# A change to a kernel

A Trainium2 kernel in Tile. Each change is traced through the code before it is run; then its result is given, and at the end why.

## The inputs

From the reference program:

~~~python
D_MODEL = 1024
BATCH = 1
SEQ = 256
DEPTH = 2
N_A_LAYERS = DEPTH // 2
N_B_LAYERS = DEPTH - N_A_LAYERS
D_FF = 2816
MOBA_HEADS = 16
MOBA_HEAD_DIM = D_MODEL // MOBA_HEADS
MOBA_BLOCK = 256
MOBA_TOPK = 3
MOBA_Q_CHUNK = 64
REL_BUCKETS = 32
REL_MAX_DIST = 128
MLA_HEADS = 16
MLA_Q_LORA = 384
MLA_KV_LORA = 256
MLA_NOPE = 64
MLA_ROPE = 32
MLA_V = 64
MLA_QK = MLA_NOPE + MLA_ROPE
ATTN_Q_BLOCK = 128
ROPE_BASE = 10000.0
EPS = 1e-6
NEG = -1e30
kernel_name = "yoco_moba_mla_macaron_adaln"
_drawn_inputs = setup_inputs
def setup_inputs(seed: int = 0) -> dict:
    key = jax.random.key(seed)
    ks = iter(jax.random.split(key, 32))
    D, F = D_MODEL, D_FF
    NA, NB = N_A_LAYERS, N_B_LAYERS
    def nrm(shape, fan_in, mult=1.0):
        return jax.random.normal(next(ks), shape, jnp.float32) * (mult * fan_in ** -0.5)
    def gain(shape):
        return 1.0 + 0.02 * jax.random.normal(next(ks), shape, jnp.float32)
    def small(shape, s=0.02):
        return s * jax.random.normal(next(ks), shape, jnp.float32)
    x = jax.random.normal(next(ks), (BATCH, SEQ, D), jnp.float32)
    c = jax.random.normal(next(ks), (BATCH, D), jnp.float32)
    offsets = jax.random.randint(next(ks), (BATCH,), 0, 1024, dtype=jnp.int32)
    positions = offsets[:, None] + jnp.arange(SEQ, dtype=jnp.int32)[None, :]
    return {
        "x": x,
        "c": c,
        "positions": positions,
        "ada_w": nrm((DEPTH, D, 9 * D), D, 0.5),
        "ada_b": small((DEPTH, 9 * D)),
        "norm_g": gain((DEPTH, 3, D)),
        "ffn_w_gate": nrm((DEPTH, 2, D, F), D),
        "ffn_w_up": nrm((DEPTH, 2, D, F), D),
        "ffn_w_down": nrm((DEPTH, 2, F, D), F),
        "rel_bias": small((REL_BUCKETS, MOBA_HEADS), 0.5),
        "moba_w_qkv": nrm((NA, D, 3 * MOBA_HEADS * MOBA_HEAD_DIM), D),
        "moba_q_g": gain((NA, MOBA_HEAD_DIM)),
        "moba_k_g": gain((NA, MOBA_HEAD_DIM)),
        "moba_w_o": nrm((NA, MOBA_HEADS * MOBA_HEAD_DIM, D), MOBA_HEADS * MOBA_HEAD_DIM),
        "kv_ada_w": nrm((D, 2 * D), D, 0.5),
        "kv_ada_b": small((2 * D,)),
        "kv_norm_g": gain((D,)),
        "w_dkv": nrm((D, MLA_KV_LORA + MLA_ROPE), D),
        "kv_a_norm_g": gain((MLA_KV_LORA,)),
        "w_uk": nrm((MLA_KV_LORA, MLA_HEADS * MLA_NOPE), MLA_KV_LORA),
        "w_uv": nrm((MLA_KV_LORA, MLA_HEADS * MLA_V), MLA_KV_LORA),
        "mla_k_g": gain((MLA_QK,)),
        "mla_w_dq": nrm((NB, D, MLA_Q_LORA), D),
        "mla_q_a_norm_g": gain((NB, MLA_Q_LORA)),
        "mla_w_uq": nrm((NB, MLA_Q_LORA, MLA_HEADS * MLA_QK), MLA_Q_LORA),
        "mla_q_g": gain((NB, MLA_QK)),
        "mla_w_o": nrm((NB, MLA_HEADS * MLA_V, D), MLA_HEADS * MLA_V),
    }
def setup_inputs(seed=0):
    import zlib
    import numpy as np
    out = dict(_drawn_inputs(seed))
    spreads = {}
    factors = {'ada_b': 2.707,
     'norm_g': 8.0,
     'moba_q_g': 8.0,
     'moba_k_g': 8.0,
     'kv_ada_b': 8.0,
     'kv_norm_g': 8.0,
     'kv_a_norm_g': 22.368,
     'mla_k_g': 23.12,
     'mla_q_a_norm_g': 8.0,
     'mla_q_g': 8.0}
    for name, (base, spread) in spreads.items():
        noise = np.random.default_rng([zlib.crc32(name.encode()), seed]).standard_normal(out[name].shape)
        drawn = base * np.exp(spread * noise) if base else spread * noise
        out[name] = __import__('jax').numpy.asarray(drawn.astype(out[name].dtype))
    for name, factor in factors.items():
        out[name] = (out[name] * factor).astype(out[name].dtype)
    return out
~~~

## The kernel

This version passes the check below. Parts that the changes do not touch are left out, as marked.

~~~python
import bisect
import heapq
import math
import random
from contextlib import ExitStack, contextmanager
import concourse.bass as bass
import concourse.tile as tile
from concourse import mybir
from concourse.masks import make_identity
from concourse._compat import with_exitstack
F32 = mybir.dt.float32
F32R = mybir.dt.float32r
BF16 = mybir.dt.bfloat16
I32 = mybir.dt.int32
AF = mybir.ActivationFunctionType
ALU = mybir.AluOpType
AX = mybir.AxisListType
PSUM = bass.MemoryType.PSUM
DRAM = bass.MemoryType.DRAM
P = 128
D = 1024
KD = D // P
S = 256
NT = S // P
F = 2816
KF = F // P
# ... lines 27 to 37 stand in the diff
FIRST_A = 1024
ADDING = 2.2
WHOLE = 2, 0, 0, 0, 0, 0, 0, 0
WARM = 9
FILL = 6
HALVES = 4
LAST = 3, 3, 3, 4.45
TURN = 5
H = 16
DH = 64
GH = 4
NG = H // GH
QL = 384
KVL = 256
RO = 32
HR = RO // 2
QK = 96
EPS = 1e-6
NEG = -1e30
NB = 32
# ... lines 58 to 85 left out
NK = KD * len(NORMS)
# ... lines 87 to 94 left out
def down_tiles(wd, steps, first, pairs, before):
    k, j = 0 if first else 2 * pairs, first + 2 * before
    for step in steps.split():
# ... lines 98 to 103 left out
def weight_tiles():
    for layer in range(2):
        for idx in range(2):
            wg, wu, wd = (("ffn_w_" + n, (layer, idx)) for n in ("gate", "up", "down"))
# ... lines 108 to 112 left out
            for f0 in range(FB if (layer, idx) != (0, 0) else B1 * P, F, S):
                for w in (wg, wu):
                    yield [(*w, f0)], 0, KD, min(S, F - f0)
                for _ in range(EARLY.get((layer, idx), {}).get(f0 // P + 2, 0)):
                    yield [(*wd, 0), (*wd, 512)], pair, 2, 512
                    pair += 2
            if (layer, idx) in STEPS:
                yield from down_tiles(wd, *[x[layer, idx] for x in (STEPS, PAIRED, PAIRS, BEFORE)])
# ... lines 121 to 146 left out
def lay_out(v):
    import numpy as np
    def tiled(w, kt):
        return w.reshape(kt, P, -1).transpose(1, 0, 2).reshape(-1)
    out = {"w": np.concatenate([
        tiled(np.concatenate([v[n][at][k0 * P:(k0 + kt) * P, c:c + cols] for n, at, c in parts], axis=1), kt)
        for parts, k0, kt, cols in weight_tiles()])}
    out["first"] = np.stack([v["ffn_w_" + n][0, 0, :, :B1 * P].reshape(KD, P, B1, P) for n in ("gate", "up")], axis=3)
    first = out["first"].reshape(KD, P, -1)
    out["first"] = np.concatenate([first[:, :, :FIRST_A].reshape(KD, -1), first[:, :, FIRST_A:].reshape(KD, -1)], axis=1)
    mats, cols, gates = [], np.zeros((P, 3, NK), np.float32), []
    for key, i in vectors():
# ... lines 159 to 166 left out
        else:
            c0 = NORMS.index(key) * KD
            cols[:, i, c0:c0 + KD] = b.reshape(KD, P).T
    gains = np.concatenate([v["norm_g"].reshape(6 * KD, P), v["kv_norm_g"].reshape(KD, P)])
    cols[:, 2] = gains.T
    c0 = NORMS.index((0, 0)) * KD
    out["near"] = np.concatenate([*[cols[:, i, c0:c0 + KD] for i in range(3)], v["c"].reshape(KD, P).T], axis=1)
# ... lines 174 to 180 left out
    out.update(ada=np.stack(mats), gates=np.concatenate(gates, axis=1), cols=np.concatenate([cols.reshape(P, -1), *more], axis=1))
# ... lines 182 to 187 left out
    return out
def bcast_row(ap, n, parts=P):
    return bass.AP(tensor=ap.tensor, offset=ap.offset, ap=[[0, parts], [1, n]])
WAKE = 100.0
BEGIN = {"PE": 740.0, "DVE": 820.0, "Activation": 740.0, "Pool": 740.0, "SP": 740.0}
FIRST_BYTE = 2300.0
PER_DMA = 50.0
SWITCH = 240.0
FROM_SHORT = 100.0
COLD = 4050.0
SETTLED = 14e3
FROM_NARROW = 5.2
TABLE = 1280.0
RATE = 330.0
FIRST_RATE = 409.5
FETCH = 19.0e3, 1250.0
FLIGHT = 8
HELD = 40e3
SOON = 600.0
# ... lines 207 to 212 stand in the diff
          (256.1, 4785), (286.18, 5435), (286.18, 5586), (286.18, 5792), (286.18, 5823), (286.18, 5869),
          (304.51, 6503), (297.63, 6565), (736.8, 25), (739.27, 45), (714.14, 80), (740.46, 105),
          (706.51, 216), (716.01, 233), (740.23, 326), (739.32, 470), (716.01, 613), (710.81, 652),
          (715.4, 690), (714.8, 974), (714.48, 1024), (739.4, 1111), (740.98, 1283), (714.48, 2144),
          (740.78, 2329), (768.3, 3678), (764.58, 3707), (780.82, 3771), (780.3, 3806), (691.62, 49179),
          (698.17, 95681), (706.04, 8876), (691.62, 8800), (691.62, 58621), (708.86, 51700), (704.47, 62287),
          (699.78, 50763), (712.42, 19487), (695.63, 22013), (715.14, 78796), (706.87, 57827),
          (709.7, 31537), (709.7, 59483), (709.46, 24293), (740.7, 68415), (740.37, 82308), (740.37, 94376),
          (743.3, 74160), (781.13, 61465), (811.88, 12545), (817.97, 81033), (818.88, 99701), (847.89, 5229),
          (848.2, 9745), (834.33, 10820), (846.71, 12792), (843.2, 16302), (849.45, 65274), (847.61, 74260),
          (843.84, 94964), (850.4, 40802), (843.74, 20747), (856.76, 78357), (847.55, 91862),
          (851.25, 94329), (841.89, 8946), (864.09, 27043), (873.33, 67171), (871.93, 67209),
          (923.47, 14765), (913.98, 46026), (908.15, 76061), (917.58, 7857), (931.73, 9518), (933.82, 81928),
          (916.28, 86272), (915.55, 99286), (919.2, 20280), (922.09, 95450), (919.94, 20364),
          (935.63, 39843), (930.65, 652), (934.33, 34680), (840.84, 36900), (708.86, 53708), (801.54, 3876),
          (830.26, 79151), (743.3, 30768), (709.71, 97589))
ENGINES = ("PE", "DVE", "Activation", "Pool", "SP")
def elements(ap):
    return math.prod(c for _, c in ap.ap[1:])
def duration(i, aps):
    kind, e = type(i).__name__, i.engine.name
    n = max([elements(x) for x in aps] or [0])
    if kind == "InstDMACopy":
        return (700.0 if e == "Pool" else 330.0), 0.0
    if e == "PE":
        if kind != "InstMatmult":
            return 12.0, 12.0
        cols, dt = elements(aps[-1]), i.ins[0].dtype
        if i.is_transpose:
            c = 109.0
        elif dt == F32R:
            c = max(256, cols) / 2.4 + 13.3
        elif dt == F32:
            c = 2 * max(112.0, cols / 1.2 + 2.5)
            if DH in (aps[-1].ap[0][1], aps[0].ap[0][1]):
                c /= 2
        else:
            c = max(29.3, cols / 2.4)
        return c, c + 165.0
    psum = any(x.tensor.space == PSUM for x in aps)
    if e == "DVE":
        if kind == "InstTensorScalarPtr":
            full = len([x for x in aps if elements(x) == n]) > 2
            d = 205.0 + (1.05 if full else 0.54) * n if n > 8 else 155.0
            if aps[-1].tensor.dtype == mybir.dt.bfloat16 and n > 8:
                d = 267.0 + 0.42 * n
            elif len(aps) > 3 and not full:
                d = 267.0 + 1.05 * n if n > 8 else d
        elif kind == "InstTensorCopy":
            d = 150.0 + (1.045 if psum else 0.53) * n
        elif kind == "InstMemset":
# ... lines 264 to 267 left out
    if e == "Activation":
        d = (165.0 if psum else 195.0) + 0.845 * n + 95.0 * (len(aps) - 2) + 15.0 * (len(i.outs) > 1)
        return (d - 110.0, d - 95.0) if len(aps) > 3 and len(i.outs) > 1 else (d - 110.0, d)
    if e == "Pool":
# ... lines 272 to 277 left out
class Order:
    def __init__(self, nc, tc, rank, held, late, anchor):
        self.tc, self.rank, self.held = tc, rank, held
        self.tiles = {t.name: t for t in tc.info.tiles}
        self.ins, self.pre, self.aps = [], [], []
        self.uses, self.opened, self.halves = {}, {}, 0
        closed, seen, masks = [], {}, {}
        for i in nc.cur_bb.bb.instructions:
            kind = type(i).__name__
            if kind == "BassTilePoolBoundary":
                if i.op == "release":
                    closed.append(i.bass_pool_name)
                else:
                    self.opened[i.bass_pool_name] = list(closed)
            elif kind != "InstRegisterMove":
                self.add(i, seen, masks)
        n = len(self.ins)
        sums = {}
        for k, (i, aps) in enumerate(zip(self.ins, self.aps)):
            if self.pe_mode(i, aps) == "short" and elements(aps[-1]) < P:
                sums.setdefault(aps[-1].tensor.name, []).append(k)
        for ks in sums.values():
            self.pre[ks[0]] = set().union(*[self.pre[k] for k in ks]).difference(ks)
        self.eng = [i.engine.name for i in self.ins]
        self.dma = [type(i).__name__ == "InstDMACopy" for i in self.ins]
# ... lines 303 to 308 stand in the diff
        self.npre = [len(p) for p in self.pre]
        for j, p in enumerate(self.pre):
            for i in p:
                self.succ[i].append(j)
        index = {i.name: k for k, i in enumerate(self.ins)}
        for x in late:
            if x in index:
                self.after[index[anchor]].append(index[x])
                self.npre[index[x]] += 1
        self.ring, self.bufs, self.rings, self.next_tile = {}, {}, {}, {}
        self.tiles_of = [[] for _ in range(n)]
        pools = {p.name: p for p in tc.info.pools}
        for name, us in self.uses.items():
            t = self.tiles[name]
            if t.space == DRAM:
                continue
            tag = str(t.tag).rsplit("_", 1)[0]
            pool = max((p for p in pools if tag.endswith("_" + p)), key=len)
            r = self.ring[name] = pool, tag
# ... lines 328 to 340 left out
    def add(self, i, seen, masks):
        me, pre, aps = len(self.ins), set(), []
        for out, xs in ((False, i.ins), (True, i.outs)):
            for ap in [x.bass_ap for x in xs if getattr(x, "bass_ap", None) is not None]:
                aps.append(ap)
                t = self.tiles.get(ap.tensor.name)
                if t is None:
                    continue
                if t.space == DRAM:
                    p0, m = ap.offset, 1
                    p1 = p0 + sum(abs(s) * (c - 1) for s, c in ap.ap) + 1
                elif t.space == PSUM:
# ... lines 353 to 367 left out
                for j, w, q0, q1, m2 in mine:
                    if (w or out or t.space == PSUM) and j != me and q0 < p1 and p0 < q1 and m & m2:
# ... lines 370 to 376 left out
        if i.engine.name == "PE":
            half = type(i).__name__ == "InstMatmult" and (DH in (aps[0].ap[0][1], aps[-1].ap[0][1]) or aps[1].ap[-1][0] == 0)
# ... lines 379 to 381 left out
        self.ins.append(i)
        self.pre.append(pre)
        self.aps.append(aps)
    def pe_mode(self, i, aps):
        if type(i).__name__ != "InstMatmult":
# ... lines 387 to 389 left out
        if i.ins[0].dtype == F32:
            return "half" if DH in (aps[-1].ap[0][1], aps[0].ap[0][1]) else "full"
        return "wide" if i.ins[0].dtype == F32R else "short"
    def transfer(self, k):
        a, o = self.aps[k][0], self.aps[k][-1]
        run = 4 * min(x.ap[-1][1] if x.ap[-1][0] == 1 else 1 for x in (a, o))
        eff = 1.0 if run >= 1024 else 0.93 if run >= 512 else 0.5 if run >= 128 else 0.03
        if self.eng[k] == "Pool" and o.tensor.name.startswith("lo"):
            eff /= ADDING
        return 4 * elements(o) * o.ap[0][1] / (RATE * eff)
    def needs(self, pe_time):
        need = [1e12] * len(self.ins)
        for k in range(len(self.ins) - 1, -1, -1):
            then = [need[s] for s in self.succ[k]]
            then += [need[self.uses[self.next_tile[t]][0]] for t in self.tiles_of[k] if t in self.next_tile]
            d = min(then) - WAKE if then else 1e12
            d -= 2200.0 + self.transfer(k) if self.dma[k] else self.cost[k][1]
            if self.eng[k] == "PE" and not (type(self.ins[k]).__name__ == "InstMatmult" and self.ins[k].is_transpose):
                d = min(d, pe_time[k])
            need[k] = min([d] + [need[s] - 1.0 for s in self.after[k]])
            if self.ins[k].name in self.rank:
                need[k] = min(need[k], 1e6 * self.rank[self.ins[k].name] - 1e8)
        return [float(k) if e == "PE" else x for k, (x, e) in enumerate(zip(need, self.eng))]
    def place(self, need, until=1e15):
        n = len(self.ins)
        left, ready, start, done = list(self.npre), [0.0] * n, [1e15] * n, [0.0] * n
        free, order = dict(BEGIN), {e: [] for e in ENGINES}
        known, avail = {e: [] for e in ENGINES}, {e: [] for e in ENGINES}
        slots = {r: [0.0] * b for r, b in self.bufs.items()}
        at = dict.fromkeys(self.rings, 0)
        users = {t: len(self.uses[t]) for t in self.ring}
        last_use, granted, waiting, asked = {}, {}, {}, {}
# ... lines 422 to 427 stand in the diff
            old = [p for p in self.opened[r[0]] if p in in_pool]
            while slots[r] and at[r] < len(l) and l[at[r]] in asked and not any(in_pool[p] for p in old):
                t = l[at[r]]
                at[r] += 1
                s = min(slots[r])
                slots[r].remove(s)
                granted[t] = max([s] + [pool_end.get(p, 0.0) for p in old])
                got.append(t)
            for t in got:
                for k in waiting.pop(t, ()):
                    consider(k)
        def consider(k):
            r = ready[k]
            for t in self.tiles_of[k]:
                if t not in granted:
                    waiting.setdefault(t, []).append(k)
                    if t not in asked:
                        asked[t] = True
                        grant(self.ring[t])
                    return
                r = max(r, granted[t] + (WAKE if granted[t] else 0.0))
            r = ready[k] = max(r, self.held.get(self.ins[k].name, 0.0))
            heapq.heappush(known[self.eng[k]], (r, k))
        def choose(e, t):
            av = avail[e]
            if e == "PE":
# ... lines 454 to 456 left out
                if x is not first and first[2] <= t and order[e] and order[e][-1] in self.pre[first[1]]:
# ... lines 458 to 460 left out
            for r, j in known[e]:
                if r < t + min(self.cost[x[1]][0], SOON) and need[j] < x[0] - 500.0:
                    fit = [y for y in av if t + self.cost[y[1]][0] <= r + 60.0]
                    if fit:
                        return min(fit)
                    if need[j] < t + 3000.0:
                        free[e] = r
# ... lines 468 to 474 left out
        while placed < n:
            t, e = 1e15, None
            for x in ENGINES:
                if x == "SP" and len(flight) >= FLIGHT:
                    free[x] = max(free[x], flight[-FLIGHT] + 50.0)
                if avail[x] or known[x]:
                    s = free[x] if avail[x] else max(free[x], known[x][0][0])
# ... lines 482 to 486 left out
            while known[e] and known[e][0][0] <= t:
                r, k = heapq.heappop(known[e])
                avail[e].append((need[k], k, r))
            x = choose(e, t)
            if x is None:
                continue
            avail[e].remove(x)
            k = x[1]
            occ, dur = self.cost[k]
            if self.table[k] and self.table[k] != table:
                table = self.table[k]
                d = max(0.0, TABLE - (t - idle_from))
                occ, dur = occ + d, dur + d
            if e == "PE" and type(self.ins[k]).__name__ == "InstMatmult":
                now, d = self.mode[k], 0.0
                if now != mode and "half" in (now, mode):
                    d = SWITCH
                elif mode == "short" != now:
                    d = FROM_SHORT
                if now == "wide":
                    wide = -5 if occ < 130.0 else wide + 1
                    if -5 < wide <= 0:
                        d += FROM_NARROW
                if t < COLD:
                    occ, dur = 2 * occ, dur + occ
# ... lines 512 to 518 stand in the diff
                    lock = max(free["DVE"], t) + self.cost[min(at_once)[1]][0]
                d = lock - t - 150.0
                occ, dur = occ + max(d, 0.0), dur + max(d, 0.0)
            if self.dma[k]:
                was = dma_free
                dma_free = max(dma_free, t + 1700.0 if t > FIRST_BYTE else 0.0) + (self.transfer(k) * RATE / FIRST_RATE + PER_DMA if t < HELD else self.transfer(k))
                if was <= FETCH[0] < dma_free:
                    dma_free += FETCH[1]
                dur = dma_free + 800.0 - t
                if e != "Pool":
                    flight.append(t + dur)
            start[k], done[k] = t, t + dur
            free[e] = t + occ
            if e == "Activation":
                idle_from = free[e]
            order[e].append(k)
            placed += 1
            for s in self.succ[k]:
                if self.eng[s] != e or self.dma[k]:
                    r = done[k] + WAKE
                else:
                    r = t + occ if e == "PE" else done[k] + 35.0
# ... lines 541 to 548 left out
            for u in self.tiles_of[k]:
                users[u] -= 1
                last_use[u] = max(last_use.get(u, 0.0), done[k])
                r = self.ring[u]
                in_pool[r[0]] -= 1
                pool_end[r[0]] = max(pool_end.get(r[0], 0.0), done[k])
# ... lines 555 to 561 left out
        self.start, self.done = start, done
        return order, max(done)
    def trial(self, at, seed, best, need):
# ... lines 565 to 567 left out
        if kind < 0.65:
            return [x + rnd.gauss(0, by) if e != "PE" and at - back <= t < at + 300.0 and rnd.random() < few else x
                    for x, t, e in zip(need, start, self.eng)]
        new, sums = list(need), {}
        for k in pe:
            if max(at - back, SETTLED) <= start[k] < at + back:
                t = self.aps[k][-1].tensor.name
# ... lines 575 to 578 left out
    def work_out(self):
        t, pe_time, best = 0.0, [0.0] * len(self.ins), None
        for k, e in enumerate(self.eng):
            if e == "PE":
                pe_time[k] = t
                t += self.cost[k][0]
        for _ in range(ROUND_OF_ORDER):
            need = self.needs(pe_time)
            order, end = self.place(need)
            best, kept = (end, order, self.start, self.done), need
            pe_time = self.start
        for at, seed in TRIALS:
            kept = self.trial(1e3 * at, seed, best, kept)
            order, end = self.place(kept)
            best = end, order, self.start, self.done
        self.best, self.kept = best, kept
        return best
    def apply(self):
        info = mybir.DependencyInfo(mybir.DependencyClass.NoSync, mybir.DependencyReason.DATA)
        for ks in self.work_out()[1].values():
            for a, b in zip(ks, ks[1:]):
                self.tc.add_manual_dep(self.ins[b], self.ins[a].name, info, reason="order")
@with_exitstack
def trunk(ctx: ExitStack, tc: tile.TileContext, a: dict, out: bass.AP):
# ... lines 603 to 605 left out
    splitp = ctx.enter_context(tc.tile_pool(name="splitp", bufs=8))
# ... lines 607 to 609 left out
    tp = ctx.enter_context(tc.tile_pool(name="tp", bufs=2))
    sp = ctx.enter_context(tc.tile_pool(name="sp", bufs=8))
    dp = ctx.enter_context(tc.tile_pool(name="dp", bufs=1, space=DRAM))
    ps_mm = ctx.enter_context(tc.tile_pool(name="ps_mm", bufs=4, space=PSUM))
    ps_tr = ctx.enter_context(tc.tile_pool(name="ps_tr", bufs=4, space=PSUM))
# ... lines 615 to 655 left out
            yield
        for n in names:
            first_rank.setdefault(n, j)
    ident = cp.tile([P, P], F32, name="ident")
    make_identity(nc, ident)
    mhalf = cp.tile([P, 8], F32, name="mhalf")
    nc.vector.memset(mhalf, -0.5)
    xs = [cp.tile([P, D], F32, name=f"x{t}") for t in range(NT)]
    pos_f = a["positions"].rearrange("o s -> (o s)")
    all_cols = cp.tile([P, 3 * NK + NT + 4 + 2 * RO], F32, name="cols")
    near_c = cp.tile([P, 4 * KD], F32, name="near")
    near = near_c.rearrange("p (i k) -> p i k", i=4)
    places = {}
    c0 = 3 * NK
    for name, n in (("pos", NT), ("moba_q", 1), ("moba_k", 1), ("q", 1), ("q_pe", RO), ("k", 1), ("k_pe", RO)):
        places[name] = all_cols[:, c0:c0 + n]
        c0 += n
    cols = all_cols[:, :3 * NK].rearrange("p (i c) -> p i c", i=3)
    m_cols = cp.tile([P, 2, NK], F32, name="m_cols")
# ... lines 675 to 687 stand in the diff
    def col_slice(i, key, k0=0, n=KD):
        c0 = NORMS.index(key) * KD + k0
        if i == 2 and key == (0, 0):
            return near[:, 2, k0:k0 + n]
        return (m_cols if i < 2 else cols)[:, i, c0:c0 + n]
    def column(key, i, k, wt):
        c = NORMS.index(key) * KD + k
        b = near[:, i, k:k + 1] if key == (0, 0) else cols[:, i, c:c + 1]
        nc.vector.tensor_tensor_reduce(wt, wt, c_b, 1.0, b, op0=ALU.mult, op1=ALU.add,
                                       accum_out=m_cols[:, i, c:c + 1])
    def scale_col(key, k0=0, n=KD):
        s = col_slice(1, key, k0, n)
        nc.vector.scalar_tensor_tensor(s, s, 1.0, col_slice(2, key, k0, n), op0=ALU.add, op1=ALU.mult)
    mods = {}
    ready = set()
    def mod(*key):
        until(lambda: key in ready)
        return mods.get(key)
    def ada_tile(j, k):
# ... lines 707 to 718 left out
    def ada_gate(j, key, row):
# ... lines 720 to 732 left out
        t = mods[key, "g"] = modp.tile([P, D], F32, tag="gate", name=nm("gate"))
# ... lines 734 to 736 left out
    def ada_stream():
        row = 0
        for j, (key, i) in enumerate(vectors()):
# ... lines 740 to 742 left out
            elif key != (0, 0):
# ... lines 744 to 758 left out
    def seven(raw):
        b = raw.rearrange("p (k h c) -> p k h c", k=2, h=2)
        t13, t24 = [adap.tile([P, 1024], F32, tag="adaw", name=nm(x)) for x in ("t13", "t24")]
        b11 = split(raw[:, :512], 512)
        b2 = split(raw[:, 1024:], 1024)
        nc.vector.tensor_tensor(t13.rearrange("p (k c) -> p k c", k=2), b[:, :, 1, :],
                                raw[:, :1024].rearrange("p (k c) -> p k c", k=2), op=ALU.subtract)
        h13 = split(t13, 1024)
        nc.vector.tensor_tensor(t24[:, :512], t13[:, 512:], raw[:, :512], op=ALU.add)
        nc.vector.tensor_tensor(t24[:, 512:], raw[:, 1024:1536], t24[:, :512], op=ALU.subtract)
        h24 = split(t24, 1024)
        b21, b22 = [[x[:, i * 512:(i + 1) * 512] for x in b2] for i in range(2)]
        t1, t3 = [[x[:, i * 512:(i + 1) * 512] for x in h13] for i in range(2)]
        t2, t4 = [[x[:, i * 512:(i + 1) * 512] for x in h24] for i in range(2)]
        return [b11, b21, b22, t4, t1, t2, t3]
    wsrc = weight_tiles()
    wq, wpos, kept_raw = [], [0], []
    def wload():
        parts, k0, kt, cols = next(wsrc)
        cols *= len(parts)
        whole = parts[0][0] == "w_dkv"
        if whole:
            raw = splitp.tile([P, kt * cols], F32, tag=("hi", "lo")[k0 // 3 % 2], name=nm("whole"))
# ... lines 782 to 788 stand in the diff
        if kt == 2 and len(parts) == 2 and cols == 1024:
            return seven(raw)
        kept_raw[:] = kept_raw[-1:] + [(raw, k0)]
        per = max(1, 1024 // cols)
# ... lines 793 to 799 stand in the diff
    n_tiles = [sum(1 for _ in weight_tiles())]
    def ahead(n):
        while len(wq) < n and n_tiles[0]:
            n_tiles[0] -= 1
            wq.append(wload())
    def nextw(look=LOOK):
        ahead(look + 1)
        return wq.pop(0)
    def mm3(ps, lh, ll, rh, rl, start, stop):
        nc.tensor.matmul(ps, lh, rh, start=start, stop=False)
        nc.tensor.matmul(ps, lh, rl, start=False, stop=False)
        nc.tensor.matmul(ps, ll, rh, start=False, stop=stop)
        pe(3 * max(256, rh.shape[-1]) * 0.422e-3)
    def mm_tile():
        return ps_mm.tile([P, 512], F32, tag="mm", name=nm("mm"))
    def tr_tile():
        return ps_tr.tile([P, 512], F32, tag="tr", name=nm("tr"))
    def at_tile():
        return ps_tr.tile([P, 512], F32, tag="tr", name=nm("at"))
    def split_evac(hi, lo, ps):
        nc.scalar.activation(hi, ps, AF.Copy)
        return nc.vector.tensor_tensor(lo, ps, hi.bitcast(F32), op=ALU.subtract)
# ... lines 822 to 841 left out
    def modulate_cols(t, r, keys, c0, n, wait):
        y = tp.tile([P, n], F32, tag="y", name=nm("y"), bufs=4)
        nc.scalar.activation(y, xs[t][:, c0:c0 + n], AF.Copy, scale=r)
        def fin():
# ... lines 846 to 849 left out
            for i, (key, h) in enumerate(keys):
                if h[1] is None:
# ... lines 852 to 862 left out
    def modulate(xT, z, key, k0, n, on_vector=False):
# ... lines 864 to 870 left out
    def split_h(h, c0, n, z):
        ks = slice(c0 // P, (c0 + n) // P)
# ... lines 873 to 897 left out
    def resid(t, half, ps, gate, last=False, part=slice(0, 512), done=512, plus=None):
        cs = slice(half * 512 + part.start, half * 512 + part.stop)
        y = tp.tile([P, 512], F32, tag="ry", name=nm("ry"), bufs=1)[:, part]
        if plus is not None:
            nc.vector.tensor_tensor(plus, ps, plus, op=ALU.add)
            ps = plus
        nc.vector.tensor_tensor(y, ps, gate[:, cs], op=ALU.mult)
        nc.vector.tensor_tensor(xs[t][:, cs], xs[t][:, cs], y, op=ALU.add)
        if last:
            cs = slice(cs.start, min(cs.start + done, cs.stop))
            nc.sync.dma_start(out[0, t * P:(t + 1) * P, cs], xs[t][:, cs])
        if not last:
            stat(t, half, y)
# ... lines 911 to 914 left out
    def ffn(layer, idx, h, after, ada_to, start=None):
        last = (layer, idx) == (1, 1)
        pairs = PAIRS.get((layer, idx), 0)
        early = EARLY.get((layer, idx), {})
        with ExitStack() as st:
# ... lines 920 to 922 left out
            def units(f, gate, up=None):
                g = gp.tile([P, S], F32, tag="gT", name=nm("g"), bufs=2)
                if up is None:
                    gate, up = gate[:, :S], gate[:, S:]
                    nc.scalar.activation(g, gate, AF.Silu)
                else:
                    u = gp.tile([P, S], F32, tag="uT", name=nm("u"), bufs=1 if start else 2)
                    for x, ps in ((g, gate), (u, up)):
# ... lines 931 to 947 left out
            strassen = {"at": (layer, idx), "pool": gp, "j": 0}
            def left_sums(f, g1, g2):
# ... lines 950 to 956 left out
                if not early and j == 0:
                    parts = [tp.tile([P, 256], F32R, tag="y", name=nm("sums"), bufs=4) for _ in range(4)]
                    for i in range(2):
                        split_evac(parts[i], parts[i + 2], s[:, i * 256:(i + 1) * 256])
                    sums[j] = [(kslice(parts[i // 2], i % 2), kslice(parts[i // 2 + 2], i % 2)) for i in range(4)]
# ... lines 962 to 969 left out
            ada_pace(ada_to, 90.0 if last else FFN_PACE, 40.0 if start else 0.0)
            accs = {t: [] for t in range(NT)}
            parts = [[], []]
            for t in range(0 if start else NT):
                for i, pl in enumerate(parts):
                    ps = mm_tile()
                    for k in range(KD):
# ... lines 977 to 979 left out
                        if last and not last_ffn:
# ... lines 981 to 1003 left out
            for f0 in range(B1 * P if start else FB, F, S):
# ... lines 1005 to 1011 left out
                parts = [[], []]
# ... lines 1013 to 1016 left out
                for f, low in [(f, low) for low in range(2) for f in fs] if both else [(f, low) for f in fs for low in range(2)]:
                    if f not in ps:
                        ps[f] = [(tr_tile if early else mm_tile)() for _ in range(2)]
                    for i, pl in enumerate(parts):
# ... lines 1021 to 1043 left out
            for half in range(2):
# ... lines 1045 to 1056 left out
                gate = mod((layer, 2 * idx), "g")
                resid(0, half, acc[0], gate)
# ... lines 1059 to 1063 left out
                resid(1, half, acc[1], gate)
            after(1)
    def pair_step(strassen, gT, sums, a, z):
        j = strassen["j"]
        strassen["j"] += 1
        k = PAIRED[strassen["at"]] + 2 * j
# ... lines 1070 to 1078 left out
        brief = BEFORE[strassen["at"]] > j
        def add(at, x, w):
            started = at in acc
            if not started:
                acc[at] = mm_tile()
            mm3(acc[at], *x, *w, start=not started, stop=False)
# ... lines 1085 to 1101 left out
    def seven_down(strassen, gT, sums, after, ada_to):
        halves = lo, hi = slice(0, 512), slice(512, 1024)
        at = strassen["at"]
        acc, pairs = strassen.setdefault("acc", {}), PAIRS[at]
        def rows(ts, half, k0, wl, stop=None):
# ... lines 1107 to 1113 left out
        first = PAIRED[at]
        end = KF if first + 2 * pairs < KF else first
        first_tail = end - TAIL
        k0 = 0 if first else 2 * pairs
# ... lines 1118 to 1122 left out
        def step_of(step):
# ... lines 1124 to 1129 left out
            pair_step(strassen, gT, sums, j == BEFORE[at], j == pairs - 1)
        steps = STEPS[at].split()
        while strassen["j"] < pairs:
            step_of(steps.pop(0))
        gate = mod((at[0], 2 * at[1]), "g")
        def base(t, half, y):
            x = xs[t][:, halves[half]]
            nc.vector.tensor_tensor(y, y, gate[:, halves[half]], op=ALU.mult)
# ... lines 1138 to 1140 left out
        if BEFORE[at]:
# ... lines 1142 to 1145 left out
        else:
            p1, p5, p6, p7 = strassen["shared"]
            u, v = [adap.tile([P, 1024], F32, tag="adaw", name=nm("u")) for _ in range(2)]
            nc.scalar.activation(u[:, lo], p1, AF.Copy)
            plus(u[:, hi], p6, u[:, lo])
            plus(v[:, lo], p7, u[:, hi])
            plus(v[:, hi], p5, u[:, hi])
        if at == (1, 1):
            base(1, 1, p5)
            rest = {(0, 0): p1, (1, 0): p7, (0, 1): p6}
        else:
            base(0, 0, u[:, lo])
            base(0, 1, v[:, hi])
            nc.vector.tensor_tensor(u[:, hi], p5, v[:, lo], op=ALU.add)
            base(1, 0, v[:, lo])
            base(1, 1, u[:, hi])
# ... lines 1162 to 1167 left out
            for t in range(NT):
                for half in range(2):
                    for k, wl in chunks:
                        rows([t], half, k, wl[half], end - 1)
                    resid(t, half, acc[t, half], gate)
# ... lines 1173 to 1177 left out
            return
        for step in steps[:-1]:
            step_of(step)
        wl = nextw()
        for t in range(NT):
            rows([t], 0, first_tail, wl, end - 1)
            resid(t, 0, acc[t, 0], gate, True, plus=rest[t, 0])
        wl = nextw()
        rows([0], 1, first_tail, wl, end - 1)
        resid(0, 1, acc[0, 1], gate, True, plus=rest[0, 1])
        more = tr_tile()[:, :256]
        scaled = adap.tile([P, TAIL * 256], F32, tag="adaw", name=nm("scaled"))
        cs = slice(768, 1024)
        raw = kept_raw[-1][0]
        nc.vector.tensor_tensor(scaled.rearrange("p (k c) -> p k c", k=TAIL), raw.rearrange("p (k c) -> p k c", k=TAIL)[:, :, 256:],
                                gate[:, None, cs].to_broadcast([P, TAIL, 256]), op=ALU.mult)
        ends = split(scaled, TAIL * 256)
        begun = (1, 1) in acc
        last = acc[1, 1] if begun else mm_tile()
        for j, w in enumerate(wl):
# ... lines 1198 to 1204 stand in the diff
    def attention(ap, g, qTs, kTs, vs, bias, oT, state, after_s=None, halves=True):
        pT, ss, sms = {}, [], []
        UNITS = [(0, [0, 1, 2, 3]), (1, [0, 2] if halves else [0, 1]), (1, [1, 3] if halves else [2, 3])]
        def scores():
            until(lambda: "late" in state or state.get("av", 0) >= g // 2 * 2)
            state.pop("late", lambda: None)()
            banks = []
            for t, es in UNITS:
                nk = P * (t + 1)
                ps = at_tile()
                ps3 = ps.rearrange("p (e k) -> p e k", k=nk)
                if halves:
                    odd = mm_tile()[:, :2 * P].rearrange("p (e k) -> p e k", k=P) if t == 0 else None
                    banks.append([(odd if odd is not None and e % 2 else ps3)[:, e // 2, :] for e in es])
                    continue
                banks.append([ps3[:, i, :] for i in range(len(es))])
                for i, e in enumerate(es):
                    nc.tensor.matmul(ps3[:, i, :], qTs(e, t), kTs(e, nk), start=True, stop=True)
            for t in range(NT if halves else 0):
# ... lines 1224 to 1229 left out
            for (t, es), ps3 in zip(UNITS, banks):
# ... lines 1231 to 1276 left out
        def values():
            pos = [at_tile().rearrange("p (r t q) -> p r t q", r=GH // 2, t=NT) for _ in range(2)]
            for po, (_, vs_, pT_) in zip(pos, state["avs"]):
# ... lines 1280 to 1287 left out
            for po, (g_, _, _) in zip(pos, state.pop("avs")):
# ... lines 1289 to 1296 left out
    def out_proj(oT, gate_key, after):
# ... lines 1298 to 1301 left out
        for t, half, k0 in ((0, 0, 0), (0, 1, 0), (1, 0, 0), (0, 0, 4), (0, 1, 4), (1, 1, 0), (1, 0, 4), (1, 1, 4)):
# ... lines 1303 to 1306 left out
            if k0:
                resid(t, half, acc[t, half], mod(gate_key, "g"))
                if half:
                    after(t)
    def head_rstd(ap, src, n, d, extra=None):
        sq = ap.tile([P, 512], F32, tag="sq", name=nm("sq"), bufs=1)[:, :n]
        nc.scalar.activation(sq, src, AF.Square, scale=d ** -0.5)
        nh = n // (d if extra is None else DH)
        v, v2, r = [small([P, 2 * GH], g)[:, :nh] for g in ("hv", "hv2", "hr")]
        nc.vector.tensor_reduce(v, sq.rearrange("p (h d) -> p h d", h=nh), axis=AX.X, op=ALU.add)
        nc.vector.tensor_scalar(v2, v, EPS if extra is None else extra, None, op0=ALU.add)
# ... lines 1318 to 1321 left out
    def bias_steps():
        V = nc.vector
        with ExitStack() as st:
# ... lines 1325 to 1349 left out
            def parts():
# ... lines 1351 to 1363 left out
            groups.append(parts)
# ... lines 1365 to 1406 left out
    def moba(h, after):
        with ExitStack() as st:
            ap = st.enter_context(tc.tile_pool(name="moba", bufs=1))
            bg = {}
            def load_bias(g):
                bg[g] = ap.tile([P, 3, P // NB, GH * NB], F32, tag="bg", name=nm("bg"))
                cs = slice(g * GH * NB, (g + 1) * GH * NB)
# ... lines 1414 to 1419 left out
            state, parts, qn, v = {}, {}, {}, {}
            def wt(nme, k):
                pl = parts.setdefault(nme, [])
# ... lines 1423 to 1448 left out
            def rows(e):
                return slice(e % 2 * DH, (e % 2 + 1) * DH)
# ... lines 1451 to 1526 left out
    def rope_apply(ap, dst, src, shape, CG, SG):
# ... lines 1528 to 1531 left out
        nc.vector.tensor_tensor(m1, src, CG, op=ALU.mult)
        nc.vector.tensor_tensor(m2, src, SG, op=ALU.mult)
        nc.vector.tensor_tensor(dst[..., :HR], m1[..., :HR], m2[..., HR:], op=ALU.subtract)
        nc.vector.tensor_tensor(dst[..., HR:], m1[..., HR:], m2[..., :HR], op=ALU.add)
    def lat_norm_T(ap, src, n, gain, lat, t):
        y = ap.tile([P, 512], F32, tag="w", name=nm("ly"), bufs=3)[:, :n]
        s = small([P, 1], "ssq0")
        nc.scalar.activation(y, src, AF.Square, scale=n ** -0.5, accum_out=s)
# ... lines 1540 to 1542 left out
        nc.vector.scalar_tensor_tensor(y, src, r, gain, op0=ALU.mult, op1=ALU.mult)
# ... lines 1544 to 1552 left out
    def mla(h, hs, after):
        with ExitStack() as st:
# ... lines 1555 to 1566 left out
            for t in range(NT):
                for i, (src, n) in ((1, (h, QL)), (0, (hs, NV))):
                    ps = mm_tile()
                    for k in range(KD):
                        if len(pls[i]) <= k:
                            pls[i] += nextw()
                        if i:
                            mm3(ps[:, :n], *hk(src[t], k), *pls[i][k], start=k == 0, stop=k == KD - 1)
                            continue
                        until(lambda: k in src[t][2])
                        nc.tensor.matmul(ps[:, :n], src[t][0][:, k * P:(k + 1) * P], pls[i][k], start=k == 0, stop=k == KD - 1)
# ... lines 1578 to 1594 left out
            def proj(t, src, pl_, nk, n):
                until(lambda: t in src[2])
                ps = mm_tile()
                for k in range(nk):
                    mm3(ps[:, :n], src[0][:, k, t * P:(t + 1) * P],
                        src[1][:, k, t * P:(t + 1) * P], *pl_[k],
# ... lines 1601 to 1650 left out
    def first(units):
        key = (0, 0)
        n1 = 2 * B1 * P
        with ExitStack() as st:
            fp = st.enter_context(tc.tile_pool(name="fp", bufs=1))
# ... lines 1656 to 1663 left out
            wt = [[splitp.tile([P, D], F32, tag=g, name=nm("adaw")) for g in ("hi", "lo")] for _ in range(KD)]
            cuts = (0, FIRST_A, n1)
            raws = [rawp.tile([P, 2048], F32, tag="raw", name=nm("raw")) for _ in range(3)]
            raws += [adap.tile([P, D], F32, tag="adaw", name=nm("raw")) for _ in range(3)]
            place = [(r[:, :FIRST_A], r[:, FIRST_A:n1]) for r in raws[:3]]
            place += [(r, fp.tile([P, n1 - FIRST_A], F32, name=nm("raw"))) for r in raws[3:]]
            place += place[3:5]
            def load_w(k):
                for w, c, e in zip(place[k], cuts, cuts[1:]):
                    src = a["first"][k, c * P:e * P].rearrange("(p f) -> p f", p=P)
                    step = (e - c) // 2 if k < 4 else e - c
                    for c1 in range(0, e - c, step):
                        with ranked(2 * k + (LAST[2 * (c > 0) + (c1 > 0)] if k < 4 else 3)):
                            nc.sync.dma_start(w[:, c1:c1 + step], src[:, c1:c1 + step])
            with ranked(0):
                nc.scalar.dma_start(near_c, a["near"])
            hold(lambda: nc.sync.dma_start(all_cols, a["cols"]))
# ... lines 1681 to 1744 left out
            for k in range(KD):
                with ranked(2 * k + 2):
# ... lines 1747 to 1753 left out
                    else:
                        part = small([P, 1], "var")
                        for c1, was, now in ((0, near[:, 0, k:k + 1], part), (D // 2, part, m_cols[:, 0, k:k + 1])):
# ... lines 1757 to 1763 left out
                    hi, lo = [fp.tile([P, n1], F32R, tag=g, name=nm(g), bufs=2) for g in ("whi", "wlo")]
                    pieces = []
                    for w, c, e in zip(place[k], cuts, cuts[1:]):
                        step = (e - c) // 2 if k < 4 else e - c
                        pieces += [(slice(c1, c1 + step), w[:, c1 - c:c1 - c + step]) for c1 in range(c, e, step)]
                    c0 = WHOLE[k] * 2 * P
                    pieces = [(slice(max(cs.start, c0), cs.stop), src[:, max(0, c0 - cs.start):]) for cs, src in pieces if cs.stop > c0]
                    if k == 0:
                        nc.scalar.activation(hi[:, pieces[0][0]], pieces[0][1], AF.Copy)
# ... lines 1773 to 1775 left out
                with ranked(2 * k + 3):
                    for j, (cs, src) in enumerate(pieces):
                        when = 2 * k + (LAST[j - len(pieces)] if k < 4 else 3)
                        with ranked(when):
                            if k or j:
                                nc.scalar.activation(hi[:, cs], src, AF.Copy)
                        with ranked(when):
                            nc.vector.tensor_tensor(lo[:, cs], src, hi.bitcast(F32)[:, cs], op=ALU.subtract)
# ... lines 1784 to 1788 left out
                for f in range(B1):
                    if f == TURN and (k == 0 or k % 2 and k + 1 < KD):
                        xT.update((j, transposed(j)) for j in range(k + 1, k + 2 + k % 2))
                    if f < WHOLE[k]:
                        for i in range(2):
                            nc.tensor.matmul(accs[f][:, i * S:(i + 1) * S], place[k][0][:, (2 * f + i) * P:(2 * f + i + 1) * P], z,
                                             start=i == k == 0, stop=i == 1 and k == KD - 1)
                        continue
                    todo = [(i, w, x) for i in range(2) for w, x in ((hi, hh), (hi, hl), (lo, hh))]
                    if k == 0:
                        todo = [(i, w, x) for w, x in ((hi, hh), (lo, hh), (hi, hl)) for i in range(2)]
# ... lines 1800 to 1828 left out
def kernel(**inputs):
# ... lines 1830 to 1833 left out
    arrays, aps = {}, {}
    for name, v in lay_out(inputs).items():
        v = np.ascontiguousarray(v)
        arrays[f"in_{name}_dram"] = v
        aps[name] = nc.dram_tensor(f"in_{name}_dram", v.shape, mybir.dt.from_np(v.dtype),
                                   kind="ExternalInput").ap()
    out = nc.dram_tensor("out_0_dram", (1, S, D), F32, kind="ExternalOutput").ap()
    with tile.TileContext(nc) as tc:
        trunk(tc, aps, out)
    r = run_bass_kernel_spmd(nc, [arrays], core_ids=[0])
    return r.results[0]["out_0_dram"]
~~~

## The check

Each version is built for the chip and then run in the instruction-level simulator with its race detector on. The run must end, and the outputs must be finite and agree with the reference within bounds. A version can fail by a data race, a semaphore race, a deadlock, NaN or inf, wrong values, a read of memory that it has not written, or a refusal by the build. The simulator fills memory that was never written with NaN and refuses most reads of bytes that still belong to an earlier tile. Tile gives a tile its slot at its first write; tiles of one tag take their slots in the order in which the code first writes them, while other ready work may be reordered; a deadlock over slots is found when the kernel is built.

## Change 1, to the kernel above

~~~diff
--- before.py
+++ after.py
@@ -27,11 +27,11 @@
 FB = 512
 TAIL = 4
 B1 = 7
-STEPS = {(1, 0): "4 p p 4 4 2 4", (1, 1): "2 4"}
+STEPS = {(1, 0): "4 p p 4 4 2 4", (1, 1): "4"}
 PAIRED = {(1, 0): 12, (1, 1): 0}
-EARLY = {(1, 1): {6: 2, 10: 2, 14: 2, 18: 2}}
+EARLY = {(1, 1): {6: 2, 10: 2, 14: 2, 18: 2, 20: 1}}
 SLOTS = 10
-DMA_AT = [("gate", f) for f in range(8, 22, 4)]
+DMA_AT = [("gate", f) for f in range(4, 22, 2)]
 BEFORE = {key: sum(EARLY.get(key, {}).values()) for key in STEPS}
 PAIRS = {key: steps.count("p") + BEFORE[key] for key, steps in STEPS.items()}
 BY_DMA = [("ffn_w_" + n, (1, 1), f * P) for n, f in DMA_AT]
@@ -207,6 +207,7 @@
 MARGIN = 400.0
 ROUND_OF_ORDER = 2
 PORT = 250.0
+GRIP = 50.0, 725.0, 577.0, 160.0
 TRIALS = ((22.03, 5), (28.53, 74), (28.53, 181), (22.87, 220), (27.57, 328), (27.57, 471), (34.83, 1096),
           (27.57, 1146), (34.83, 1166), (34.09, 1219), (28.32, 1242), (77.25, 1896), (73.85, 2210),
           (76.12, 2335), (73.61, 2357), (71.99, 2487), (76.66, 2524), (211.8, 3769), (256.1, 4752),
@@ -303,6 +304,9 @@
         self.cost = [duration(i, a) for i, a in zip(self.ins, self.aps)]
         self.mode = [self.pe_mode(i, a) for i, a in zip(self.ins, self.aps)]
         self.two = [type(i).__name__ in ("InstTensorTensor", "InstCustomDveAnt") for i in self.ins]
+        self.grips = [type(i).__name__ == "InstTensorScalarAffineSelect" for i in self.ins]
+        self.port = [e == "DVE" and all(x.tensor.space not in (PSUM, DRAM) for x in a) and max(elements(x) for x in a) > 8
+                     for e, a in zip(self.eng, self.aps)]
         self.table = [{"Silu": "s", "Sin": "s", "Exp": "e"}.get(str(getattr(i, "func", "")).rsplit(".", 1)[-1])
                       if e == "Activation" else None for i, e in zip(self.ins, self.eng)]
         self.succ, self.after = [[] for _ in range(n)], [[] for _ in range(n)]
@@ -422,6 +426,7 @@
         in_pool, pool_end = {}, {}
         for t, r in self.ring.items():
             in_pool[r[0]] = in_pool.get(r[0], 0) + users[t]
+        gripped, porting = (0.0, 0.0), 0.0
         flight, dma_free, mode, table, idle_from, wide, paired = [], FIRST_BYTE, None, None, 0.0, 0, 0.0
         def grant(r):
             l, got = self.rings[r], []
@@ -512,7 +517,20 @@
                 occ, dur, mode = occ + d, dur + d, now
             if e == "DVE" and self.two[k]:
                 paired = t + occ
-            if e == "Pool" and not self.dma[k]:
+            if e == "DVE" and self.port[k]:
+                d = max(0.0, gripped[1] - t) if t >= gripped[0] else 0.0
+                occ, dur = occ + d, dur + d
+                porting = t + occ
+            if e == "Pool" and self.grips[k]:
+                soon = [x[:2] for x in avail["DVE"]] + [(need[j], j) for r, j in known["DVE"] if r < t + GRIP[0]]
+                lock = since = max(porting, t)
+                if soon and free["DVE"] < t + GRIP[0] and self.port[min(soon)[1]]:
+                    lock = max(free["DVE"], t) + self.cost[min(soon)[1]][0]
+                    since = lock - 20.0
+                dur = max(GRIP[1], lock - t + GRIP[2])
+                occ = dur - 70.0
+                gripped = since, t + dur - GRIP[3]
+            elif e == "Pool" and not self.dma[k]:
                 at_once = [x for x in avail["DVE"]] + [(need[j], j) for r, j in known["DVE"] if r < t + PORT]
                 lock = paired
                 if at_once and free["DVE"] < t + PORT and self.two[min(at_once)[1]]:
@@ -675,13 +693,13 @@
     g_cols = cp.tile([P, 6 * KD], F32, name="g_cols")
     gate_d = [dp.tile([D], F32, name=f"gate_d{i}") for i in range(6)]
     c_b = cp.tile([P, D], F32, name="c_b")
-    def split(src, n, by_dma=False):
+    def split(src, n, again=None):
         hi = splitp.tile([P, n], F32R, tag="hi", name=nm("hi"))
         lo = splitp.tile([P, n], F32R, tag="lo", name=nm("lo"))
         nc.scalar.activation(hi, src, AF.Copy)
-        if by_dma:
+        if again is not None:
             nc.scalar.activation(lo, src, AF.Copy, scale=-1.0)
-            nc.gpsimd.dma_start(lo.bitcast(F32), src, accum_op=ALU.add)
+            nc.gpsimd.dma_start(lo, again.bitcast(F32R), accum_op=ALU.add)
             return hi, lo
         nc.vector.tensor_tensor(lo, src, hi.bitcast(F32), op=ALU.subtract)
         return hi, lo
@@ -782,7 +800,8 @@
         else:
             raw = rawp.tile([P, kt * cols], F32, tag="raw", name=nm("raw"))
         n = P * kt * cols
-        nc.sync.dma_start(raw, a["w"][wpos[0]:wpos[0] + n].rearrange("(p f) -> p f", p=P))
+        place = a["w"][wpos[0]:wpos[0] + n].rearrange("(p f) -> p f", p=P)
+        nc.sync.dma_start(raw, place)
         wpos[0] += n
         if whole:
             return [raw[:, j * cols:(j + 1) * cols] for j in range(kt)]
@@ -793,7 +812,8 @@
         pairs = []
         for k0 in range(0, kt, per):
             n = min(per, kt - k0)
-            hi, lo = split(raw[:, k0 * cols:(k0 + n) * cols], n * cols, parts[0] in BY_DMA and k0 >= kt // 2)
+            at = slice(k0 * cols, (k0 + n) * cols)
+            hi, lo = split(raw[:, at], n * cols, place[:, at] if parts[0] in BY_DMA and k0 >= kt // 2 else None)
             for j in range(n):
                 pairs.append((hi[:, j * cols:(j + 1) * cols], lo[:, j * cols:(j + 1) * cols]))
         return pairs
@@ -1198,7 +1218,10 @@
             mm3(last[:, :256], *gT[first_tail + j, 1], *[x[:, :256] for x in w], start=j == 0 and not begun, stop=j == TAIL - 1)
         for j in range(TAIL):
             mm3(more, *gT[first_tail + j, 1], *[x[:, j * 256:(j + 1) * 256] for x in ends], start=j == 0, stop=j == TAIL - 1)
-        resid(1, 1, last, gate, True, done=256)
+        if begun:
+            resid(1, 1, last, gate, True, done=256)
+        else:
+            resid(1, 1, last[:, :256], gate, True, part=slice(0, 256))
         nc.vector.tensor_tensor(xs[1][:, cs], more, xs[1][:, cs], op=ALU.add)
         nc.scalar.dma_start(out[0, P:, cs], xs[1][:, cs])
         after(1)
~~~

### Trace

1. The hunks, in order.
- Constants: `STEPS[(1, 1)]` goes from "2 4" to "4". `EARLY[(1, 1)]` gains `20: 1`. `DMA_AT` goes from f = 8, 12, 16, 20 to f = 4, 6, ..., 20.
- `GRIP` is a new constant of the time model.
- `Order.__init__` gains the lists `self.grips` and `self.port`.
- `place` gains the locals `gripped` and `porting`, plus new delays for DVE and Pool.
- `split`: the flag becomes `again`, a DRAM view. The accumulating DMA writes `lo` as F32R and reads DRAM instead of `raw`.
- `wload`: names `place` and passes `place[:, at]`.
- `seven_down`: the final `resid` on (1, 1) gets a branch for `begun` false, on columns 512:768 of `xs[1]`.

2. Counts. `BEFORE[(1,1)]` was 2+2+2+2 = 8 and becomes 9. `PAIRS` counts no "p" in "4", so it is 0 + 9 = 9. Pairs j = 0..8 cover k = 0..17. In `down_tiles`, `k = 0 if first else 2 * pairs` with `PAIRED` 0 gives k = 18, and step "4" covers 18..21. In `seven_down`, `end = KF if first + 2 * pairs < KF` gives 18 < 22, so end = 22, `first_tail` = 18 and `k0` = 18. The old code covered 16, 17 with the "2". Every k is covered once, before and after.

3. Does the weight stream match the consumers? `for f0 in range(FB ..., F, S)` runs 512, 768, ..., 2560. The key `f0 // P + 2` is 6 at 512, 18 at 2048, 20 at 2304 and 22 at 2560. The new entry therefore yields one `[(*wd, 0), (*wd, 512)]` tile after the up tile of f0 = 2304. Counting earlier pairs 2+2+2+2, its row tile is 16. `pair_step` uses `k = PAIRED + 2 * j` = 16, the same. The left operands are gT 16 and 17, from f0 = 2048, before f = 18 and 19. The ffn lines that call the early pair are left out; the existing keys follow the same spacing (key 18 uses k 12..15, with 16 and 17 the newest). The tile is kt 2, two parts, 1024 columns, so `wload` returns `seven(raw)`, as for the others.

4. `pair_step` with j = 8: `brief = BEFORE > j` is 9 > 8, true, as for j = 0..7. In `seven_down`, `while strassen["j"] < pairs` is 9 < 9, so no step is popped and `steps` = ["4"]. `steps[:-1]` is empty, and the code goes straight to the tail.

5. The tail without step "2". Before, step "2" added to all four `acc[t, half]`. Now the tail's `rows` adds to acc (0,0), (1,0) and (0,1). Does it start them? The body of `rows` is left out. The printed `k0` equals 18 = `first_tail`; a start tested on absence from `acc`, as in `add`, begins there only the keys that the pairs have not made. The old step "2" also began through this tail path's accumulators, at k0 = 16. The printed lines show nothing tied to 16.

6. Accumulator (1,1): `begun = (1, 1) in acc` is now false, since only (0,0), (1,0) and (0,1) exist. The keys added by pairs share `acc` through `add`, so could a pair key equal (1, 1)? Those keys are left out. With `begun` false, `last = mm_tile()` and j = 0 has `start` true. Only `last[:, :256]` is written by four `mm3`. Columns 256:512 of that bank are never written, so the old `resid(1, 1, last, ...)` would read unwritten PSUM. The new branch passes `last[:, :256]` with `part=slice(0, 256)`. The unwritten half is not read.

If `begun` were true through some unseen key, the old full-width branch runs; that is not shown to happen.

7. Shapes in the new `resid`: cs = 512:768; `y` is sliced by `part` to 256; gate is 512:768; ps is 256 wide. The DMA slice is 512 to min(512+512, 768) = 768. Columns 768:1024 come from `more`, four k tiles with weights already scaled by gate, added to `xs[1][:, cs]`, then stored by `nc.scalar.dma_start`. Pair sums for all 512:1024 enter through `base(1, 1, p5)`. The old code also added gate × step 2 to 768:1024; that part is now in pair 8. Output columns are each stored once and the sum is whole.

8. PSUM banks. `mm` has 4 bufs. The shared sums held 4 `tr` tiles and are evacuated before the tail (the BEFORE branch is left out). The tail uses four, in order (0,0), (1,0), (0,1), last. Each of the first three is read by a `resid` as it finishes. `more` uses the `tr` tag. The demand is no higher than the old four open at once, and no cycle shows.

9. `kept_raw[-1][0]` must be the half-1 tail tile. It is the last tile of the stream, [P, 4*512], so `raw.rearrange(k=TAIL)` gives 512 columns and `[:, :, 256:]` matches `scaled`. Dropping the two "2" tiles does not change what is last.

10. BY_DMA. Keys are `("ffn_w_gate", (1, 1), f * P)` with f*P = 512..2560 by 256, all nine f0 values. kt = 8, cols = 256, per = 4, so `k0 >= kt // 2` selects k0 = 4, `at` = 1024:2048 of `place`'s 2048. Are the bytes the same as `raw[:, at]`? `raw` is loaded from `place` itself, and `place` is formed before `wpos[0] += n`. Yes. The array `w` is an external input, never written, so nothing needs to order that read.

11. Ordering on `lo`: ACT writes -hi, the Pool DMA reads and adds, then matmuls read. The Trainium skill's DMA page says an accumulate reads its destination and writes later with nothing holding the bytes; it needs semaphores on both sides. Both accesses name the tile `lo`, so Tile's tracking supplies the waits. `raw` loses a DMA reader, which only frees its slot sooner.

12. The dtype. Is an F32R destination legal with accumulate? The same page puts accumulate and cast both on SWDGE, and says a float32r source is read as float32 and a float32r destination always casts. The queue is `nc.gpsimd`, so it qualifies for both. Since the source is read as full float32, x - hi keeps its low bits and is rounded only as `lo`. Had x been rounded first, `lo` would vanish; that sentence excludes it. Whether the builder accepts accumulate together with this cast is not stated; nothing printed refuses it.

13. The time model. `self.eng` is set before `self.port`. `max(elements(x) for x in a)` would raise on a DVE instruction without operands; the printed DVE calls all have an output. `soon` holds pairs (need, j): `x[:2]` from `avail`, built pairs from `known`. `gripped` has two entries. The `elif` leaves DMA on Pool untouched. New delays alter only times; `place` still takes instructions as predecessors and slots allow, so its order stays achievable.

14. Forecast: the counts close at 18, and the riskiest new access is the F32R accumulate from `place[:, at]`, closed by the SWDGE rule and by the input never being written. The second is the half-written `last`, closed by `last[:, :256]` with `part=slice(0, 256)`. What remains is a builder refusal of the cast with accumulate, or a slot cycle in unseen ffn lines. A pass is expected.

Verdict before the run: it passes the check (chance of passing: 77 in 100).

### Result

The version passed the check.

## Why change 1 passed

A near version read memory that it had not written, or went out of bounds:

~~~text
RuntimeError: Attempt to read data for psum tensor mm_2315_10753 (id: 388) accessed memory that's potentially conflicting with
  - mm_1946_9084 (line 834, id: 326)
~~~

From that version to this one:

~~~diff
--- before.py
+++ after.py
@@ -1219,5 +1219,8 @@
         for j in range(TAIL):
             mm3(more, *gT[first_tail + j, 1], *[x[:, j * 256:(j + 1) * 256] for x in ends], start=j == 0, stop=j == TAIL - 1)
-        resid(1, 1, last, gate, True, done=256)
+        if begun:
+            resid(1, 1, last, gate, True, done=256)
+        else:
+            resid(1, 1, last[:, :256], gate, True, part=slice(0, 256))
         nc.vector.tensor_tensor(xs[1][:, cs], more, xs[1][:, cs], op=ALU.add)
         nc.scalar.dma_start(out[0, P:, cs], xs[1][:, cs])
~~~

The place nearest to breaking is the last accumulator of `seven_down`. With `STEPS[(1, 1)]` cut to "4" and nine early pairs, `while strassen["j"] < pairs` pops nothing and `steps[:-1]` is empty. The printed tail lines then use `acc` only at (0, 0), (1, 0) and (0, 1), and `begun` is false: part of the code that fills `acc` is left out, but with `begun` true the near version below and this one would make the same call and could not differ in result. So `last = mm_tile()` is a fresh bank. Its only writes are the four `mm3(last[:, :256], ...)`; columns 256 to 511 get none.

The near version differs only in calling `resid(1, 1, last, gate, True, done=256)` without a branch. With the default `part`, `nc.vector.tensor_tensor(y, ps, gate[:, cs], op=ALU.mult)` reads all 512 columns. Its message reports a read of an `mm` PSUM tensor whose bytes conflict with an earlier `mm` tile: the unwritten half still belonged to that earlier tile. The message names no instruction; that it is this read follows from the two versions differing only here. The rule, that the simulator refuses most reads of bytes that a tile has not written and that still belong to an earlier tile, comes from the message and the stated check.

The passing version reads `last[:, :256]` with `part=slice(0, 256)`, so columns 512 to 767 of `xs[1]` get their tail from `last`, and 768 to 1023 get their tail from `more`.

The trace in hindsight. Step 6 decided it, with step 7 for the shapes; the near version's message confirms the read that step 6 described.

Step 5 is loosely worded in "The old step "2" also began through this tail path's accumulators": the old "2" ran earlier, through `step_of`, in `for step in steps[:-1]`.

Steps 3, 5, 6 and 8 rested on left-out lines: the early pair call, `rows`, the pair keys, the BEFORE branch. The pass settles step 12's doubt about accumulating into F32R, and step 14's doubt about a slot cycle. Nothing here was run on a chip.

To carry over. When a change removes the step that first filled an accumulator, check which columns the remaining matmuls write in the fresh PSUM tile, and that every later read stays inside them.
